# A change to a kernel

A Trainium2 kernel in raw Bass. Each change is traced through the code before it is run; then its result is given, and at the end why.

## The inputs

From the reference program:

~~~python
D_MODEL = 1024
BATCH = 1
SEQ = 256
DEPTH = 2
N_MIXERS = 2
N_ATTN_LAYERS = (DEPTH + 1) // 2
N_GDN_LAYERS = DEPTH // 2
D_FF = 2816
NORM_EPS = 1e-6
ATTN_Q_HEADS = 16
ATTN_KV_HEADS = 4
ATTN_HEAD_DIM = 64
ATTN_GROUP = ATTN_Q_HEADS // ATTN_KV_HEADS
WINDOW = 128
ATTN_BLOCK = 128
ROPE_DIM = ATTN_HEAD_DIM // 4
ROPE_THETA = 500000.0
ATTN_Q_W = ATTN_Q_HEADS * ATTN_HEAD_DIM
ATTN_KV_W = ATTN_KV_HEADS * ATTN_HEAD_DIM
ATTN_IN = ATTN_Q_W + 2 * ATTN_KV_W
GDN_HEADS = 8
GDN_DK = 128
GDN_DV = 128
GDN_CONV = 4
GDN_CHUNK = 64
GDN_QK_W = GDN_HEADS * GDN_DK
GDN_V_W = GDN_HEADS * GDN_DV
GDN_CONV_W = 2 * GDN_QK_W + GDN_V_W
GDN_IN = GDN_CONV_W + GDN_V_W + 2 * GDN_HEADS
kernel_name = "hybrid_swa_sink_gdn_macaron"
_drawn_inputs = setup_inputs
def setup_inputs(seed: int = 0) -> dict:
    key = jax.random.key(seed)
    ks = jax.random.split(key, 24)
    f32 = jnp.float32
    def nrm(k, shape, fan_in):
        return jax.random.normal(k, shape, f32) * (fan_in ** -0.5)
    def gain(k, shape):
        return 1.0 + 0.05 * jax.random.normal(k, shape, f32)
    x = jax.random.normal(ks[0], (BATCH, SEQ, D_MODEL), f32)
    positions = (jnp.arange(SEQ, dtype=jnp.int32)[None, :]
                 + jax.random.randint(ks[1], (BATCH, 1), 0, 4096, dtype=jnp.int32))
    dt = jnp.exp(jax.random.uniform(ks[17], (N_GDN_LAYERS, GDN_HEADS), f32, np.log(1e-3), np.log(1e-1)))
    return {
        "x": x,
        "positions": positions,
        "ffn1_norm": gain(ks[2], (DEPTH, D_MODEL)),
        "ffn1_w_gate_up": nrm(ks[3], (DEPTH, D_MODEL, 2 * D_FF), D_MODEL),
        "ffn1_w_down": nrm(ks[4], (DEPTH, D_FF, D_MODEL), D_FF),
        "mix_norm": gain(ks[5], (DEPTH, D_MODEL)),
        "ffn2_norm": gain(ks[6], (DEPTH, D_MODEL)),
        "ffn2_w_gate_up": nrm(ks[7], (DEPTH, D_MODEL, 2 * D_FF), D_MODEL),
        "ffn2_w_down": nrm(ks[8], (DEPTH, D_FF, D_MODEL), D_FF),
        "attn_w_in": nrm(ks[9], (N_ATTN_LAYERS, D_MODEL, ATTN_IN), D_MODEL),
        "attn_b_in": 0.02 * jax.random.normal(ks[10], (N_ATTN_LAYERS, ATTN_IN), f32),
        "attn_sinks": jax.random.normal(ks[11], (N_ATTN_LAYERS, ATTN_Q_HEADS), f32),
        "attn_w_out": nrm(ks[12], (N_ATTN_LAYERS, ATTN_Q_W, D_MODEL), ATTN_Q_W),
        "attn_b_out": 0.02 * jax.random.normal(ks[13], (N_ATTN_LAYERS, D_MODEL), f32),
        "gdn_w_in": nrm(ks[14], (N_GDN_LAYERS, D_MODEL, GDN_IN), D_MODEL),
        "gdn_conv_w": nrm(ks[15], (N_GDN_LAYERS, GDN_CONV, GDN_CONV_W), GDN_CONV),
        "gdn_A_log": jnp.log(jax.random.uniform(ks[16], (N_GDN_LAYERS, GDN_HEADS), f32, 1.0, 16.0)),
        "gdn_dt_bias": dt + jnp.log(-jnp.expm1(-dt)),
        "gdn_norm_w": gain(ks[18], (N_GDN_LAYERS, GDN_DV)),
        "gdn_w_out": nrm(ks[19], (N_GDN_LAYERS, GDN_V_W, D_MODEL), GDN_V_W),
        "final_norm": gain(ks[20], (D_MODEL,)),
    }
def setup_inputs(seed=0):
    import zlib
    import numpy as np
    out = dict(_drawn_inputs(seed))
    spreads = {}
    factors = {'gdn_norm_w': 2.681}
    for name, (base, spread) in spreads.items():
        noise = np.random.default_rng([zlib.crc32(name.encode()), seed]).standard_normal(out[name].shape)
        drawn = base * np.exp(spread * noise) if base else spread * noise
        out[name] = __import__('jax').numpy.asarray(drawn.astype(out[name].dtype))
    for name, factor in factors.items():
        out[name] = (out[name] * factor).astype(out[name].dtype)
    return out
~~~

## The kernel

This version passes the check below. Parts that the changes do not touch are left out, as marked.

~~~python
from contextlib import ExitStack
import numpy as np
import concourse.bass as bass
from concourse import mybir
ALU = mybir.AluOpType
# ... lines 6 to 11 stand in the diff
D = 1024
SEQ = 256
TT = SEQ // P
KT = D // P
# ... lines 16 to 19 left out
BANK = 512
UNIT = 2048
RING = 4
HQ, HKV, DH = 16, 4, 64
PAIRS = HQ // 2
# ... lines 25 to 47 left out
E_FFN, E_ATT, E_GDN = [0, 2, 3, 5], 1, 4
GDN_COLS = [part * D + g * HG * DK for g in range(NG) for part in range(4)]
ATT_COLS = [D, 0, BANK]
A_LOADS = G_LOADS = 4
GATE_G = 7
NORM_ROWS, CONV_ROWS = 2 * 3 * KT, CONV * 3 * D // P
# ... lines 54 to 60 stand in the diff
RESIDUAL_UNIT = [U_ATT, U_FFN[1], U_FFN[2], U_GDN, U_FFN[3], U_END]
PHASE_UNIT = [U_FFN[0], U_ATT, U_FFN[1], U_FFN[2], U_GDN, U_FFN[3]]
POOL_UNITS = [U_GDN + 5 + 2 * n for n in range(4 * NG)]
def splits(u):
# ... lines 65 to 69 left out
FILLS = [f for i in range(0, len(ITEMS), 2)
         for f in ([(i, i + 1)] if ITEMS[i][0] == 0 else [(i,), (i + 1,)])]
ITEM_FILL = [n for n, items in enumerate(FILLS) for _ in items]
STEPS = len(ITEMS) + 3
PROBS = 4
Q_BIAS_STEP, Q_STEP = 4, 5
FIRST_FILLS = 6
Q_FILL = FIRST_FILLS + sum(items[-1] + 2 <= Q_STEP for items in FILLS)
FILL_NO = [FIRST_FILLS + n + (2 if items[-1] + 2 > Q_STEP else 0) for n, items in enumerate(FILLS)]
OUTS = [(c, t) for c in range(2) for t in range(TT)]
OUT_LAST = [max(i for i, (t1, p) in enumerate(ITEMS) if t1 == t and p // HALF_PAIRS == c) for c, t in OUTS]
OUT_PV = [ITEM_FILL[i] + 1 for i in OUT_LAST]
# ... lines 82 to 93 left out
def build(nc, x, positions, ffn1_norm, ffn1_w_gate_up, ffn1_w_down, mix_norm, ffn2_norm,
# ... lines 95 to 97 left out
    with ctx:
        def sb(name, shape, dt=F32, where=ctx):
            return where.enter_context(nc.sbuf_tensor(name, shape, dt))
        def sem(name):
            return ctx.enter_context(nc.semaphore(name))
        x_sb = sb("x_sb", [P, TT, D])
        xT_hi = sb("xT_hi", [P, KT, SEQ], F32R)
        xT_lo = sb("xT_lo", [P, KT, SEQ], F32R)
        w_raw = [sb(f"w_raw{i}", [P, UNIT]) for i in range(RING)]
        w_hi = [sb(f"w_hi{i}", [P, UNIT], F32R) for i in range(RING)]
        w_lo = [sb(f"w_lo{i}", [P, UNIT], F32R) for i in range(RING)]
        y_sb = sb("y_sb", [P, TT, D])
        ident = sb("ident", [P, P])
# ... lines 111 to 126 left out
        with ExitStack() as att_mem:
            a_oT_hi = sb("a_oT_hi", [P, KT, SEQ], F32R, att_mem)
            a_oT_lo = sb("a_oT_lo", [P, KT, SEQ], F32R, att_mem)
            b_in = sb("b_in", [P, 3 * BANK], F32, att_mem)
            b_out = sb("b_out", [P, D], F32, att_mem)
            sink = sb("sink", [P, HQ], F32, att_mem)
            nsink = sb("nsink", [P, HQ], F32, att_mem)
            k_pad = [sb(f"k_pad{t}", [P, HKV, 2, P], F32, att_mem) for t in range(TT)]
# ... lines 135 to 141 stand in the diff
            sm_nmax = sb("sm_nmax", [P, TT * PAIRS, 2], F32, att_mem)
            sm_off = sb("sm_off", [P, TT * PAIRS, 2], F32, att_mem)
            sm_sink = sb("sm_sink", [P, TT * PAIRS, 2], F32, att_mem)
            sm_sum = sb("sm_sum", [P, TT * PAIRS, 2], F32, att_mem)
            sm_total = sb("sm_total", [P, TT * PAIRS, 2], F32, att_mem)
            sm_inv = sb("sm_inv", [P, TT * PAIRS, 2], F32, att_mem)
            pos_i = sb("pos_i", [P, TT], I32, att_mem)
            pos_f = sb("pos_f", [P, TT], F32, att_mem)
            invf = sb("invf", [P, 8, ROT], F32, att_mem)
            ang = sb("ang", [P, 2, TT, 8 * ROT], F32, att_mem)
            turns = sb("turns", [P, 2, TT, 8 * ROT], F32, att_mem)
            sincos = sb("sincos", [P, 2, TT, 8, ROT], F32, att_mem)
            rot = [sb(f"rot{i}", [P, 8, ROT], F32, att_mem) for i in range(4)]
# ... lines 155 to 183 left out
        bank = [ctx.enter_context(nc.psum_tensor(f"bank{i}", [P, BANK], F32)) for i in range(8)]
        ENTER_BANKS = [4, 2]
        ACC = [(6, 7), (0, 1)]
        GATE_UP = [(6, 7), (0, 1), (2, 3)]
# ... lines 188 to 193 stand in the diff
        unit_done = sem("unit_done")
        x_loaded = [sem(f"x_loaded{t}") for t in range(TT)]
        rows_loaded = sem("rows_loaded")
        conv_loaded = sem("conv_loaded")
# ... lines 198 to 219 left out
        a_mask = sem("a_mask")
# ... lines 221 to 226 left out
        q_biased = sem("q_biased")
        k_rot = sem("k_rot")
        v_both = sem("v_both")
        q_rot = sem("q_rot")
# ... lines 231 to 237 stand in the diff
        pv_done = sem("pv_done")
        o_hi_ready = sem("o_hi_ready")
        o_lo_ready = sem("o_lo_ready")
        g_loaded = sem("g_loaded")
# ... lines 242 to 300 left out
        def wait_split(eng, u0, i=0):
            if u0 in POOL_UNITS:
                eng.wait_ge(pool_split, splits(u0))
            else:
                eng.wait_ge(split_ready, splits(u0) + 4 * i)
        def block_columns(ap, b, odd):
            return ap.rearrange("p (n h b) -> p n h b", h=2, b=b)[:, :, odd, :]
        def looped(i):
            return not isinstance(i, int)
        block = ctx.enter_context(nc.Block())
        def raw_wait(u0, i):
            return 32 * (u0 // RING + 1) + 32 * i
        @block.sync
        def _(sp):
            def load(u0, i, src):
                if u0 >= RING or looped(i):
                    wait_split(sp, u0 - RING, i)
                for half in range(2):
                    dst, s = src(half)
                    sp.dma_start(dst(w_raw[u0 % RING]), s).then_inc(raw_loaded[u0 % RING], 16)
            def gate_up(u0, i, w, kh, c):
# ... lines 322 to 327 stand in the diff
            def columns(u0, w, kh, col):
                v = w.rearrange("(h s t p) n -> h s p t n", h=2, s=2, t=2, p=P)
                load(u0, 0, lambda s: (
                    lambda raw: raw[:, s * D:(s + 1) * D].rearrange("p (t n) -> p t n", t=2),
                    v[kh, s][:, :, col:col + BANK]))
            def ffn(f, w_gu, w_down):
                u = U_FFN[f]
                for kh in range(2):
                    gate_up(u + kh, 0, w_gu, kh, 0)
                def two_chunks(i):
                    for c in range(2):
                        for kh in range(2):
                            gate_up(u + 2 + 2 * c + kh, i, w_gu, kh, 2 * i + 1 + c)
# ... lines 341 to 346 stand in the diff
            ffn(0, ffn1_w_gate_up[0], ffn1_w_down[0])
            for n, col in enumerate(ATT_COLS):
                for kh in range(2):
                    columns(U_ATT + 2 * n + kh, attn_w_in[0], kh, col)
# ... lines 351 to 354 left out
            for n, col in enumerate(GDN_COLS):
                for kh in range(2):
                    columns(U_GDN + 2 * n + kh, gdn_w_in[0], kh, col)
# ... lines 358 to 360 left out
            for t in range(TT):
                sp.wait_ge(y_ready, t + 1)
                sp.dma_start(out[0, t * P:(t + 1) * P, :], y_sb[:, t, :]).then_inc(out_stored, 16)
            sp.wait_ge(out_stored, 16 * TT)
        @block.gpsimd
        def _(pool):
            steps = [0]
            def after(ins):
                steps[0] += 1
                ins.then_inc(pool_step, 1)
                pool.wait_ge(pool_step, steps[0])
            after(pool.memset(ident[:], 0.0))
            pool.affine_select(ident[:], ident[:], pattern=[[-1, P]], compare_op=ALU.not_equal, fill=1.0,
                               base=0, channel_multiplier=1).then_inc(ident_ready, 1)
            pool.wait_ge(unit_done, U_ATT)
            for t in range(TT):
# ... lines 377 to 382 stand in the diff
            pool.affine_select(score_mask[:, 1, :], score_mask[:, 1, :], pattern=[[-1, P]],
                               compare_op=ALU.is_ge, fill=MASKED, base=0,
                               channel_multiplier=1).then_inc(a_mask, 1)
            def rotate(v, t, heads):
# ... lines 387 to 392 left out
                after(pool.tensor_tensor(m[3], r1, sin, ALU.mult))
                pool.tensor_tensor(r1, m[0], m[1], ALU.subtract)
                return pool.tensor_tensor(r2, m[2], m[3], ALU.add)
            pool.wait_ge(rope_ready, 1)
            for t in range(TT):
                pool.wait_ge(k_row, t + 1)
                after(rotate(k_pad[t][:, :, 0, 0:DH], t, HKV))
                pool.tensor_copy(k_pad[t][:, :, 1, DH:P], k_pad[t][:, :, 0, 0:DH]).then_inc(k_rot, 1)
                pool.wait_ge(v_row, t + 1)
                pool.tensor_copy(v_pad[t][:, :, 1, DH:P], v_pad[t][:, :, 0, 0:DH]).then_inc(v_both, 1)
            for c in range(2):
                for t in range(TT):
                    pool.wait_ge(q_biased, 2 * c + t + 1)
                    rotate(y_sb[:, t, c * BANK:(c + 1) * BANK].rearrange("p (h d) -> p h d", d=DH), t,
                           BANK // DH).then_inc(q_rot, 1)
                    pool.wait_ge(q_rot, 2 * c + t + 1)
            pool.wait_ge(a_loaded, 16 * A_LOADS)
            for t in range(TT):
                pool.wait_ge(xT_psum, 4 * E_ATT + 4)
                pool.wait_ge(ssq_ready, TT * (E_ATT + 1))
                pool.tensor_tensor(x_sb[:, t, :], x_sb[:, t, :], b_out[:], ALU.add).then_inc(bias_added, 1)
# ... lines 414 to 445 left out
            def split_lo(u):
                pool.wait_ge(hi_ready, u + 1)
                pool.tensor_tensor(w_lo[u % RING][:], w_raw[u % RING][:], w_hi[u % RING][:].bitcast(F32),
                                   ALU.subtract).then_inc(pool_split, 1)
# ... lines 450 to 477 left out
        def _(act):
            steps = [0]
            def split_hi(u0, i=0):
                act.wait_ge(raw_loaded[u0 % RING], raw_wait(u0, i))
                if u0 >= RING:
                    act.wait_ge(unit_done, u0 - RING + 1 + 4 * i)
                act.activation(w_hi[u0 % RING][:], w_raw[u0 % RING][:], ACT.Copy).then_inc(hi_ready, 1)
            def square(e, t, src, junk):
                act.activation(junk, src, ACT.Square, accum_out=ssq[:, t:t + 1]).then_inc(ssq_ready, 1)
            def root(n, cols=slice(0, TT)):
                act.wait_ge(inv_ready, n)
                act.activation(rstd[:, cols], inv_ms[:, cols], ACT.Sqrt).then_inc(rstd_ready, 1)
            def enter_hi(e, ns=range(4)):
                for n in ns:
                    t, half = quarters(e)[n]
                    act.wait_ge(xT_psum, 4 * e + n + 1)
                    for j in range(4):
                        kt = 4 * half + j
                        z = act.activation(xT_hi[:, kt, t * P:(t + 1) * P],
                                           bank[ENTER_BANKS[t] + half][:, j * P:(j + 1) * P], ACT.Copy,
                                           scale=norm_cols[:, norm_col(e, kt):norm_col(e, kt) + 1])
                    z.then_inc(xT_hi_ready, 1)
            def hT_hi_part(f, j, i):
                act.wait_ge(hT_psum, NCH * f + j + 1 + 2 * i)
                act.activation(hT_hi[:, bass.ds((j + 2 * i) * BANK, BANK)], bank[4 + j % 2][:],
                               ACT.Copy).then_inc(hT_hi_ready, 1)
            def gate_chunk(f, j, i, before):
                u, c = U_FFN[f] + 2 * j, NCH * f + j
                act.wait_ge(unit_done, u + 2 + 4 * i)
                for t in range(TT):
                    if c >= 2 or looped(i):
                        act.wait_ge(h_ready, 2 * (c - 2) + t + 1 + 4 * i)
                    act.activation(silu_g[j % 2][:, t, :], bank[gu_banks(j)[t]][:, 0:FC], ACT.Silu,
                                   scale=rstd[:, t:t + 1]).then_inc(silu_ready, 1)
                split_hi(u + 4, i)
                if before:
                    hT_hi_part(f, j - 1, i)
                split_hi(u + 5, i)
# ... lines 516 to 525 stand in the diff
                    square(e, t, x_sb[:, t, :], y_sb[:, t, :])
                split_hi(u + RING - 1)
                if f == 3:
                    act.wait_ge(unit_done, U_FFN[3])
                    act.dma_start(final_w[:], final_norm.rearrange("(o n) -> o n", o=1).broadcast_to([P, D])
# ... lines 531 to 534 left out
                if f == 0:
                    act.wait_ge(cols_psum, 2)
                    act.activation(conv_cols[:], bank[5][:, 0:CONV_ROWS], ACT.Copy).then_inc(conv_cols_ready, 1)
                def two_chunks(i):
                    gate_chunk(f, 1, i, True)
                    gate_chunk(f, 2, i, True)
                rounds(act, f, two_chunks)
                for d in range(DOWN_UNITS - 1):
                    if u + GU_UNITS + d + RING < U_END:
# ... lines 544 to 557 stand in the diff
            act.dma_start(b_in[:], attn_b_in[0:1, :].broadcast_to([P, 3 * BANK])).then_inc(a_loaded, 16)
            act.dma_start(b_out[:], attn_b_out[0:1, :].broadcast_to([P, D])).then_inc(a_loaded, 16)
            act.dma_start(sink[:], attn_sinks[0:1, :].broadcast_to([P, HQ])).then_inc(a_loaded, 16)
            act.dma_start(pos_i[:], positions.rearrange("o (t p) -> p (o t)", p=P),
                          allow_slow_non_contiguous=True).then_inc(a_loaded, 16)
            for t in range(TT):
                square(E_ATT, t, x_sb[:, t, :], y_sb[:, t, :])
            split_hi(U_ATT + RING - 1)
# ... lines 566 to 569 left out
            def att_evac(f, dst, src):
                act.wait_ge(a_fill, f + 1)
                act.activation(dst, src, ACT.Copy).then_inc(a_evac, 1)
            split_hi(U_ATT + 4)
            split_hi(U_ATT + 5)
            for f in range(4):
                t, half = f // 2, f % 2
                att_evac(f, kzT[:, 2 * half:2 * half + 2, :, t * P:(t + 1) * P],
                         bank[4 + f % 2][:].rearrange("p (k e n) -> p k e n", k=2, e=2))
            split_hi(U_ATT + 6)
            def q_evac(c, f0):
                for t in range(TT):
                    att_evac(f0 + t, qT[:, 4 * c:4 * c + 4, t * P:(t + 1) * P],
                             bank[4 + (f0 + t) % 2][:].rearrange("p (k n) -> p k n", k=4))
            q_evac(0, 4)
            for s in range(STEPS + 1):
                if s < len(ITEMS):
                    t, p = ITEMS[s]
# ... lines 588 to 596 stand in the diff
                        if n >= 2:
                            act.wait_ge(pv_done, n - 1)
                        att_evac(FILL_NO[n], probT[n % 2][:], bank[4 + FILL_NO[n] % 2][:])
                if s == Q_STEP:
                    q_evac(1, Q_FILL)
                for n, (c, t) in enumerate(OUTS):
                    if s == OUT_STEP[n]:
                        act.wait_ge(pv_done, OUT_PV[n])
                        act.activation(a_oT_hi[:, 4 * c:4 * c + 4, t * P:(t + 1) * P],
                                       bank[2 * c + t][:].rearrange("p (k n) -> p k n", k=4),
                                       ACT.Copy).then_inc(o_hi_ready, 1)
            for n in range(7, 10):
                split_hi(U_ATT + n)
            for d in range(OUT_UNITS - 1):
                split_hi(U_ATT_OUT + d + RING)
# ... lines 612 to 614 left out
            for t in range(TT):
                act.wait_ge(resid_ready, 4 * (E_GDN - 1) + 2 * t + 2)
                square(E_GDN, t, x_sb[:, t, :], y_sb[:, t, :])
                root(RSTD_GDN + t + 1, slice(t, t + 1))
            enter_hi(E_GDN)
# ... lines 620 to 622 left out
            act.dma_start(head_vec[:, 0, :], gdn_A_log[0:1, :].broadcast_to([P, GH])).then_inc(g_loaded, 16)
            act.dma_start(head_vec[:, 1, :], gdn_dt_bias[0:1, :].broadcast_to([P, GH])).then_inc(g_loaded, 16)
            act.dma_start(norm_w[:], gdn_norm_w[0:1, :].broadcast_to([P, DK])).then_inc(g_loaded, 16)
# ... lines 626 to 628 left out
            act.activation(wba_hi[:, :, 0:2 * GH], wba[:], ACT.Copy).then_inc(wba_hi_ready, 1)
# ... lines 630 to 645 left out
            def squares(g, f, row, signal):
                t = f % 2
                act.wait_ge(g_fill, FILLS_G * g + f + 1)
                for h in range(HG):
                    z = act.activation(Lm[t][:, h, :], bank[4 + f % 2][:, h * DK:(h + 1) * DK], ACT.Square,
                                       accum_out=sc[:, row, t, h:h + 1])
                z.then_inc(signal, 1)
            def g_copy(g, f, dst):
                act.wait_ge(g_fill, FILLS_G * g + f + 1)
                act.activation(dst, bank[4 + f % 2][:].rearrange("p (h n) -> p h n", h=HG),
                               ACT.Copy).then_inc(g_evac_act, 1)
            def copy(ready, value, dst, b, signal):
                act.wait_ge(ready, value)
                act.activation(dst, bank[b][:].rearrange("p (h n) -> p h n", h=HG), ACT.Copy).then_inc(signal, 1)
            for g in range(NG):
                def b_and_a():
                    act.wait_ge(ba_psum, 1)
                    act.activation(ba_T[:], bank[6][:, 0:SEQ], ACT.Copy).then_inc(ba_ready, 1)
# ... lines 664 to 667 left out
                if g == 0:
                    act.wait_ge(gate_dve, 3)
                    act.activation(gates[:, 7], gates[:, 0], ACT.Exp, scale=-1.0).then_inc(gate_act, 1)
                    act.activation(gates[:, 8], gates[:, 6], ACT.Exp).then_inc(gate_act, 1)
                    act.activation(head_vec[:, 2, :], head_vec[:, 0, :], ACT.Exp).then_inc(gate_act, 1)
                    act.wait_ge(gate_act, 3)
                    act.activation(gates[:, 9], gates[:, 8], ACT.Ln, bias=1.0).then_inc(gate_act, 1)
                    act.wait_ge(gate_dve, 9)
                    act.activation(gates[:, 3], gates[:, 2], ACT.Exp).then_inc(gate_act, 1)
                    act.activation(gates[:, 4], gates[:, 5], ACT.Exp).then_inc(gate_act, 1)
# ... lines 678 to 683 left out
                for t in range(TT):
                    act.wait_ge(decay_diff, TT * g + t + 1)
                    act.activation(Lm[t][:], Lm[t][:], ACT.Exp, scale=-1.0).then_inc(decay_exp, 1)
# ... lines 687 to 715 left out
                for t in range(TT):
                    act.wait_ge(g_fill, FILLS_G * g + 12 + t + 1)
                    act.activation(g_oT_hi[:, HG * g:HG * (g + 1), t * P:(t + 1) * P],
                                   bank[4 + t][:].rearrange("p (h n) -> p h n", h=HG),
                                   ACT.Copy).then_inc(o_hi_ready, 1)
# ... lines 721 to 729 left out
        def _(dve):
            steps = [0]
            def after(ins):
                steps[0] += 1
                ins.then_inc(vec_step, 1)
                dve.wait_ge(vec_step, steps[0])
            def split_lo(u0, i=0):
                dve.wait_ge(hi_ready, u0 + 1 + 4 * i)
                dve.tensor_tensor(w_lo[u0 % RING][:], w_raw[u0 % RING][:], w_hi[u0 % RING][:].bitcast(F32),
                                  ALU.subtract).then_inc(split_ready, 1)
            def residual(e, n, factor):
# ... lines 741 to 745 left out
                dve.scalar_tensor_tensor(x_sb[:, t, half * BANK:(half + 1) * BANK], bank[ACC[t][half]][:],
                                         factor, x_sb[:, t, half * BANK:(half + 1) * BANK],
                                         ALU.mult, ALU.add).then_inc(resid_ready, 1)
            def enter_lo(e, n):
                t, half = quarters(e)[n]
                dve.wait_ge(xT_hi_ready, 4 * e + n + 1)
                for j in range(4):
                    kt = 4 * half + j
                    z = dve.scalar_tensor_tensor(
                        xT_lo[:, kt, t * P:(t + 1) * P], bank[ENTER_BANKS[t] + half][:, j * P:(j + 1) * P],
                        norm_cols[:, norm_col(e, kt):norm_col(e, kt) + 1],
                        xT_hi[:, kt, t * P:(t + 1) * P].bitcast(F32), ALU.mult, ALU.subtract)
                z.then_inc(xT_lo_ready, 1)
# ... lines 759 to 762 left out
            def hT_lo_part(f, j, i):
                dve.wait_ge(hT_hi_ready, NCH * f + j + 1 + 2 * i)
                at = bass.ds((j + 2 * i) * BANK, BANK)
                dve.tensor_tensor(hT_lo[:, at], bank[4 + j % 2][:], hT_hi[:, at].bitcast(F32),
                                  ALU.subtract).then_inc(hT_lo_ready, 1)
            def gate_chunk(f, j, i, before):
                u, c = U_FFN[f] + 2 * j, NCH * f + j
                for t in range(TT):
                    dve.wait_ge(silu_ready, 2 * c + t + 1 + 4 * i)
                    if t == 0 and (c >= 2 or looped(i)):
# ... lines 773 to 776 left out
                split_lo(u + 4, i)
                if before:
                    hT_lo_part(f, j - 1, i)
                split_lo(u + 5, i)
            def enter(e, factor, scaled=False):
                if scaled:
                    for t in range(TT):
                        for half in range(2):
                            residual(e, 2 * t + half, factor)
                        inverse_rms(TT * e + t + 1, slice(t, t + 1))
                        dve.wait_ge(rstd_ready, RSTD_GDN + t + 1)
                        dve.tensor_scalar(diag_rstd[:, t, :], ident[:], rstd[:, t:t + 1], None,
                                          ALU.mult).then_inc(diag_ready, 1)
                    for n in range(4):
                        enter_lo(e, n)
                    split_lo(PHASE_UNIT[e] + 2)
                else:
# ... lines 794 to 807 stand in the diff
                u = U_FFN[f]
                enter(E_FFN[f], factor)
                split_lo(u + RING - 1)
                dve.wait_ge(rstd_ready, RSTD_FFN[f])
# ... lines 812 to 815 left out
                rounds(dve, f, two_chunks)
                for d in range(DOWN_UNITS - 2):
                    if u + GU_UNITS + d + RING < U_END:
                        split_lo(u + GU_UNITS + d + RING)
# ... lines 820 to 826 stand in the diff
            dve.wait_ge(a_loaded, 16 * A_LOADS)
            dve.tensor_scalar(nsink[:], sink[:], -1.0, None, ALU.mult)
            for r in range(ROT):
                dve.memset(invf[:, :, r:r + 1], float(INV_FREQ[r]))
            after(dve.tensor_copy(pos_f[:], pos_i[:]))
# ... lines 832 to 834 left out
            after(z)
            after(dve.tensor_scalar(ang[:, 1], ang[:, 0], 0.0, None, ALU.add))
            dve.tensor_scalar(turns[:, 0], ang[:, 0], 1.0 / TWO_PI, None, ALU.mult)
            after(dve.tensor_scalar(turns[:, 1], ang[:, 1], 1.0 / TWO_PI, 0.25, ALU.mult, ALU.add))
            after(dve.tensor_scalar(turns[:], turns[:], ROUND, None, ALU.add))
            after(dve.tensor_scalar(turns[:], turns[:], ROUND, None, ALU.subtract))
            for part in TURN:
                after(dve.scalar_tensor_tensor(ang[:], turns[:], -part, ang[:], ALU.mult, ALU.add))
            after(dve.tensor_scalar(ang[:, 1], ang[:, 1], TWO_PI / 4, None, ALU.add))
# ... lines 844 to 847 left out
            for t in range(TT):
                for dst, col, signal in ((k_pad, 0, k_row), (v_pad, HKV * DH, v_row)):
                    dve.scalar_tensor_tensor(
                        dst[t][:, :, 0, 0:DH], bank[ATT_BANKS[0][t]][:, col:col + HKV * DH].rearrange(
                            "p (h d) -> p h d", d=DH), rstd[:, t:t + 1],
                        b_in[:, D + col:D + col + HKV * DH].rearrange("p (h d) -> p h d", d=DH),
                        ALU.mult, ALU.add).then_inc(signal, 1)
            split_lo(U_ATT + 4)
            split_lo(U_ATT + 5)
            def q_bias(c):
                dve.wait_ge(unit_done, U_ATT + 4 + 2 * c)
                for t in range(TT):
                    dve.scalar_tensor_tensor(y_sb[:, t, c * BANK:(c + 1) * BANK], bank[ATT_BANKS[1 + c][t]][:], rstd[:, t:t + 1],
                                             b_in[:, c * BANK:(c + 1) * BANK], ALU.mult,
# ... lines 862 to 883 stand in the diff
                if 0 < s <= len(ITEMS):
                    i = s - 1
                    t, p = ITEMS[i]
                    keys = (t + 1) * P
                    dve.wait_ge(exp_done, i + 1)
                    after(dve.tensor_tensor(sm_total[:, i, :], sm_sum[:, i, :], sm_sink[:, i, :], ALU.add))
                    after(dve.reciprocal(sm_inv[:, i, :], sm_total[:, i, :]))
                    for h in range(2):
                        z = dve.tensor_scalar(prob[i % PROBS][:, h, 0:keys], prob[i % PROBS][:, h, 0:keys],
# ... lines 893 to 896 left out
                for n, (c, t) in enumerate(OUTS):
                    if s == OUT_STEP[n]:
                        dve.wait_ge(o_hi_ready, n + 1)
                        dst = slice(t * P, (t + 1) * P)
                        dve.tensor_tensor(a_oT_lo[:, 4 * c:4 * c + 4, dst],
                                          bank[2 * c + t][:].rearrange("p (k n) -> p k n", k=4),
                                          a_oT_hi[:, 4 * c:4 * c + 4, dst].bitcast(F32),
                                          ALU.subtract).then_inc(o_lo_ready, 1)
            for n in range(7, 10):
                split_lo(U_ATT + n)
            for d in range(OUT_UNITS - 2):
                split_lo(U_ATT_OUT + d + RING)
# ... lines 909 to 915 left out
            dve.tensor_tensor(wba_lo[:, :, 0:2 * GH], wba[:], wba_hi[:, :, 0:2 * GH].bitcast(F32),
                              ALU.subtract).then_inc(wba_ready, 1)
# ... lines 918 to 943 left out
            for g in range(NG):
                hs = slice(HG * g, HG * (g + 1))
                conv(g, 0)
                if g == 0:
# ... lines 948 to 955 left out
                    dve.wait_ge(gate_dve, gate(dve.tensor_scalar(gates[:, 7], gates[:, 7], 1.0, None, ALU.add)))
# ... lines 957 to 1007 left out
                for t in range(TT):
# ... lines 1009 to 1011 left out
                    dve.scalar_tensor_tensor(X[t][:], X[t][:], -1.0,
                                             ident[:].unsqueeze(1).broadcast_to([P, HG, P]),
                                             ALU.mult, ALU.add).then_inc(X_ready, 1)
# ... lines 1015 to 1020 left out
                for n, b in enumerate(LEVELS):
# ... lines 1022 to 1026 left out
                    for t in range(TT):
                        if n < nl - 1:
                            dve.wait_ge(Z_psum, TT * ((nl - 1) * g + n) + t + 1)
                            dve.tensor_tensor(block_columns(flat(X[t]), b, 0), block_columns(flat(X[t]), b, 0),
                                              narrow(Z_BANK[t], b), ALU.subtract).then_inc(X_ready, 1)
                        else:
                            dve.wait_ge(ZT_psum, TT * g + t + 1)
                            dve.tensor_tensor(
                                block_columns(flat(XT[t]), b, 1)[0:b], block_columns(flat(XT[t]), b, 1)[0:b],
                                narrow(ZT_BANK[t], b)[0:b], ALU.subtract).then_inc(XT_ready, 1)
# ... lines 1037 to 1045 left out
                dve.tensor_tensor(Lm[1][:].rearrange("p h n -> p (h n)"),
                                  Lm[1][:].rearrange("p h n -> p (h n)"), bank[O_BANK[1]][:],
                                  ALU.add).then_inc(O_ready, 1)
# ... lines 1049 to 1061 left out
                for t in range(TT):
                    dve.wait_ge(o_hi_ready, 4 + TT * g + t + 1)
                    dst = slice(t * P, (t + 1) * P)
                    dve.tensor_tensor(g_oT_lo[:, HG * g:HG * (g + 1), dst],
                                      bank[4 + t][:].rearrange("p (h n) -> p h n", h=HG),
                                      g_oT_hi[:, HG * g:HG * (g + 1), dst].bitcast(F32),
                                      ALU.subtract).then_inc(o_lo_ready, 1)
# ... lines 1069 to 1074 left out
            for t in range(TT):
                inverse_rms(TT * 6 + t + 1, slice(t, t + 1))
                dve.wait_ge(rstd_ready, RSTD_FINAL + t + 1)
                dve.scalar_tensor_tensor(y_sb[:, t, :], x_sb[:, t, :], rstd[:, t:t + 1], final_w[:],
                                         ALU.mult, ALU.mult).then_inc(y_ready, 1)
        @block.tensor
        def _(pe):
# ... lines 1082 to 1085 left out
            def xT(kt, t):
                at = slice(t * P, (t + 1) * P)
                return xT_hi[:, kt, at], xT_lo[:, kt, at]
            def ring(u0, at):
                return w_hi[u0 % RING][:, at], w_lo[u0 % RING][:, at]
            def enter(e, n):
                t, half = quarters(e)[n]
                if e == 0:
                    pe.wait_ge(x_loaded[t], 16)
                elif e == E_GDN:
                    pe.wait_ge(diag_ready, t + 1)
                else:
                    pe.wait_ge(resid_ready, 4 * (e - 1) + n + 1)
                for j in range(4):
                    kt = 4 * half + j
                    dst = bank[ENTER_BANKS[t] + half][:, j * P:(j + 1) * P]
                    src = x_sb[:, t, kt * P:(kt + 1) * P]
                    if e == E_GDN:
                        z = pe.matmul(dst, src, diag_rstd[:, t, :], start=True, stop=True)
                    else:
# ... lines 1106 to 1121 stand in the diff
                if j and (c >= 2 or looped(i)):
                    pe.wait_ge(h_ready, 2 * (c - 1) + 4 * i)
                for kh in range(2):
                    in_unit(u + kh, i, kh, gu_banks(j), E_FFN[f] if j == 0 else None)
            def h_transposes(f, j, i):
                c = NCH * f + j
                pe.wait_ge(h_ready, 2 * c + 2 + 4 * i)
                for k in range(2):
                    for t in range(TT):
                        z = pe.transpose(bank[4 + j % 2][:, k * SEQ + t * P:k * SEQ + (t + 1) * P],
                                         h_row[j % 2][:, t, k * P:(k + 1) * P], ident[:])
                z.then_inc(hT_psum, 1)
            def out_unit(u0, d, n, operand, ready, e):
                wait_split(pe, u0 + d)
                for m, (t, half) in enumerate(quarters(e)):
                    ready(2 * d, t)
                    for j in range(2):
                        kt = 2 * d + j
# ... lines 1140 to 1151 stand in the diff
                        enter(e, m)
            def hT(kt, t):
                at = slice(kt * SEQ + t * P, kt * SEQ + (t + 1) * P)
                return hT_hi[:, at], hT_lo[:, at]
            def ffn(f, e_next):
                gate_chunk(f, 0, 0)
                if f == 0:
                    pe.wait_ge(conv_loaded, 16)
                    pe.transpose(bank[5][:, 0:CONV_ROWS], conv_rows[:],
                                 ident[0:CONV_ROWS, 0:CONV_ROWS]).then_inc(cols_psum, 1)
# ... lines 1162 to 1174 left out
            pe.transpose(bank[0][:, 0:NORM_ROWS], norm_rows[:], ident[0:NORM_ROWS, 0:NORM_ROWS]).then_inc(cols_psum, 1)
            for n in range(2):
                enter(0, n)
# ... lines 1178 to 1182 left out
            def a_fill4(f, sources):
                b = a_bank(f)
                for n, s in enumerate(sources):
                    z = pe.transpose(b[:, n * P:(n + 1) * P], s, ident[:])
                z.then_inc(a_fill, 1)
            def q_part(ms):
                for m in ms:
                    kh, t, j = m // 8, m // 4 % 2, m % 4
                    if m % 8 == 0:
                        wait_split(pe, U_ATT + 4 + kh)
                    z = products(bank[ATT_BANKS[2][t]][:], xT(4 * kh + j, t),
                                 ring(U_ATT + 4 + kh, slice(j * BANK, (j + 1) * BANK)),
                                 start=(kh == 0 and j == 0), stop=(kh == 1 and j == 3))
                    if m % 8 == 7:
                        z.then_inc(unit_done, 1)
            def q_fills(c, f):
                for t in range(TT):
                    pe.wait_ge(q_rot, 2 * c + t + 1)
                    a_fill4(f + t, [y_sb[:, t, c * BANK + m * P:c * BANK + (m + 1) * P] for m in range(4)])
            for n in range(2):
                for kh in range(2):
                    in_unit(U_ATT + 2 * n + kh, 0, kh, ATT_BANKS[n], E_ATT if n == 0 else None)
            for t in range(TT):
                pe.wait_ge(k_rot, t + 1)
                for half in range(2):
                    a_fill4(2 * t + half, [k_pad[t][:, 2 * half + m // 2, m % 2, :] for m in range(4)])
                q_part(range(4 * t, 4 * t + 4))
# ... lines 1210 to 1225 stand in the diff
                    t, p = ITEMS[items[0]]
                    if items[-1] == s - 2:
                        pe.wait_ge(prob_ready, items[-1] + 1)
                        if t == 0:
                            a_fill4(FILL_NO[n], [prob[i % PROBS][:, h, 0:P] for h in range(2) for i in items])
                        else:
                            a_fill4(FILL_NO[n], [prob[items[0] % PROBS][:, h, b * P:(b + 1) * P]
# ... lines 1233 to 1235 left out
                for n, items in enumerate(FILLS):
                    t, p = ITEMS[items[0]]
                    if items[-1] == s - 3:
                        pe.wait_ge(a_evac, FILL_NO[n] + 1)
# ... lines 1240 to 1253 left out
            def att_o(kt, t):
                at = slice(t * P, (t + 1) * P)
# ... lines 1256 to 1275 left out
            def channel_unit(u0, kh, banks, e=None):
                wait_split(pe, u0)
                if e is not None:
                    pe.wait_ge(xT_lo_ready, 4 * e + quarters(e).index((TT - 1, kh)) + 1)
# ... lines 1280 to 1405 left out
            def gdn_o(kt, t):
                at = slice(t * P, (t + 1) * P)
# ... lines 1408 to 1433 left out
~~~

## The check

Each version is built for the chip and then run in the instruction-level simulator with its race detector on. The run must end, and the outputs must be finite and agree with the reference within bounds. A version can fail by a data race, a semaphore race, a deadlock, NaN or inf, wrong values, a read of memory that it has not written, or a refusal by the build. The simulator fills memory that was never written with NaN and refuses most reads of bytes that still belong to an earlier tile.

## Change 1, to the kernel above

~~~diff
--- before.py
+++ after.py
@@ -6,6 +6,7 @@
 ACT = mybir.ActivationFunctionType
 F32 = mybir.dt.float32
 F32R = mybir.dt.float32r
+BF16 = mybir.dt.bfloat16
 I32 = mybir.dt.int32
 AX = mybir.AxisListType.X
 P = 128
@@ -54,7 +55,7 @@
 def norm_col(e, kt):
     return (e % 3) * 2 * KT + (e // 3) * KT + kt
 def quarters(e):
-    if e in (E_GDN, 6):
+    if e in (0, E_GDN, 6):
         return [(t, half) for t in range(TT) for half in range(2)]
     return [(t, half) for half in range(2) for t in range(TT)]
 RSTD_FFN, RSTD_ATT, RSTD_GDN, RSTD_FINAL = [1, 3, 4, 7], 2, 4, 7
@@ -135,7 +136,8 @@
             v_pad = [sb(f"v_pad{t}", [P, HKV, 2, P], F32, att_mem) for t in range(TT)]
             kzT = sb("kzT", [P, HKV, 2, SEQ], F32, att_mem)
             qT = sb("qT", [P, PAIRS, SEQ], F32, att_mem)
-            score_mask = sb("score_mask", [P, 2, P], F32, att_mem)
+            score_mask = sb("score_mask", [P, 2, P], BF16, att_mem)
+            ident_bf = sb("ident_bf", [P, P], BF16, att_mem)
             prob = [sb(f"prob{i}", [P, 2, SEQ], F32, att_mem) for i in range(PROBS)]
             probT = [sb(f"probT{i}", [P, BANK], F32, att_mem) for i in range(2)]
             sm_max = sb("sm_max", [P, TT * PAIRS, 2], F32, att_mem)
@@ -188,6 +190,8 @@
         def gu_banks(j):
             return GATE_UP[0] if j == 0 else GATE_UP[1] if j % 2 else GATE_UP[2]
         raw_loaded = [sem(f"raw_loaded{i}") for i in range(RING)]
+        first_hi = sem("first_hi")
+        first_split = sem("first_split")
         hi_ready = sem("hi_ready")
         split_ready = sem("split_ready")
         pool_split = sem("pool_split")
@@ -231,7 +235,6 @@
         a_fill = sem("a_fill")
         a_evac = sem("a_evac")
         score_done = sem("score_done")
-        score_read = sem("score_read")
         max_ready = sem("max_ready")
         exp_done = sem("exp_done")
         prob_ready = sem("prob_ready")
@@ -322,6 +325,8 @@
                 v = w.rearrange("(h t p) (g c n) -> h g c p t n", h=2, t=4, p=P, g=2, c=NCH)
                 load(u0, i, lambda g: (
                     lambda raw: raw[:].rearrange("p (t g n) -> p t g n", t=4, g=2)[:, :, g, :], v[kh, g, c]))
+                if u0 == 0:
+                    load_x(1)
             def rows(u0, w, d):
                 v = w.rearrange("(d t p) n -> d t p n", t=2, p=P)
                 load(u0, 0, lambda t: (lambda raw: raw[:, t * D:(t + 1) * D], v[d, t]))
@@ -341,6 +346,9 @@
                 rounds(sp, f, two_chunks)
                 for d in range(DOWN_UNITS):
                     rows(u + GU_UNITS + d, w_down, d)
+            def load_x(t):
+                sp.dma_start(x_sb[:, t, :], x[0, t * P:(t + 1) * P, :]).then_inc(x_loaded[t], 16)
+            load_x(0)
             for n, w in enumerate([ffn1_norm, mix_norm, ffn2_norm]):
                 sp.dma_start(norm_rows[n * 2 * KT:(n + 1) * 2 * KT, :],
                              w.rearrange("l (t p) -> (l t) p", p=P)).then_inc(rows_loaded, 16)
@@ -377,6 +385,7 @@
                 pool.memset(k_pad[t][:], 0.0)
                 z = pool.memset(v_pad[t][:], 0.0)
             z.then_inc(a_zero, 1)
+            pool.tensor_copy(ident_bf[:], ident[:])
             after(pool.memset(score_mask[:], 0.0))
             pool.affine_select(score_mask[:, 0, :], score_mask[:, 0, :], pattern=[[1, P]],
                                compare_op=ALU.is_gt, fill=MASKED, base=0, channel_multiplier=-1)
@@ -516,10 +525,9 @@
             def ffn(f):
                 e, u = E_FFN[f], U_FFN[f]
                 if f == 0:
-                    enter_hi(e, range(2))
-                    split_hi(1)
-                    enter_hi(e, range(2, 4))
-                    split_hi(2)
+                    enter_hi(e, range(1, 4))
+                    for n in range(1, 3):
+                        split_hi(n)
                 else:
                     enter_hi(e)
                 for t in range(TT):
@@ -544,14 +552,17 @@
                         split_hi(u + GU_UNITS + d + RING)
                     if d == 0:
                         hT_hi_part(f, NCH - 1, 0)
-            for t in range(TT):
-                act.dma_start(x_sb[:, t, :], x[0, t * P:(t + 1) * P, :]).then_inc(x_loaded[t], 16)
             act.dma_start(conv_rows[:],
                           gdn_conv_w[0].rearrange("j (t p) -> (j t) p", p=P)).then_inc(conv_loaded, 16)
             act.wait_ge(cols_psum, 1)
             act.activation(norm_cols[:], bank[0][:, 0:NORM_ROWS], ACT.Copy).then_inc(cols_ready, 1)
             act.wait_ge(cols_ready, 1)
-            split_hi(0)
+            act.wait_ge(raw_loaded[0], raw_wait(0, 0))
+            for j in range(4):
+                at = slice(j * BANK, (j + 1) * BANK)
+                act.activation(w_hi[0][:, at], w_raw[0][:, at], ACT.Copy).then_inc(first_hi, 1)
+                if j == 0:
+                    enter_hi(0, range(1))
             ffn(0)
             enter_hi(E_ATT)
             act.wait_ge(unit_done, U_ATT)
@@ -588,9 +599,11 @@
                     keys = (t + 1) * P
                     pr = prob[s % PROBS]
                     act.wait_ge(max_ready, s + 1)
+                    if s >= PROBS:
+                        act.wait_ge(a_fill, FILL_NO[ITEM_FILL[s - PROBS]] + 1)
                     for h in range(2):
-                        act.activation(pr[:, h, 0:keys], pr[:, h, 0:keys], ACT.Exp,
-                                       bias=sm_nmax[:, s, h:h + 1], accum_out=sm_sum[:, s, h:h + 1])
+                        act.activation(pr[:, h, 0:keys], bank[6 + s % 2][:, h * keys:(h + 1) * keys], ACT.Exp,
+                                       scale=DH ** -0.5, bias=sm_nmax[:, s, h:h + 1], accum_out=sm_sum[:, s, h:h + 1])
                     act.activation(sm_sink[:, s, :], sm_off[:, s, :], ACT.Exp).then_inc(exp_done, 1)
                 for n, items in enumerate(FILLS):
                     if items[-1] == s - 2:
@@ -794,14 +807,14 @@
                     if e:
                         for n in range(3):
                             residual(e, n, factor)
-                    enter_lo(e, 0)
+                        enter_lo(e, 0)
                     enter_lo(e, 1)
-                    if e == 0:
-                        split_lo(1)
                     if e:
                         residual(e, 3, factor)
                     enter_lo(e, 2)
                     enter_lo(e, 3)
+                    if e == 0:
+                        split_lo(1)
                     split_lo(PHASE_UNIT[e] + 2)
                     inverse_rms(TT * (e + 1))
             def ffn(f, factor):
@@ -820,7 +833,13 @@
                     if d == 0:
                         hT_lo_part(f, NCH - 1, 0)
             dve.wait_ge(cols_ready, 1)
-            split_lo(0)
+            for j in range(4):
+                at = slice(j * BANK, (j + 1) * BANK)
+                dve.wait_ge(first_hi, j + 1)
+                dve.tensor_tensor(w_lo[0][:, at], w_raw[0][:, at], w_hi[0][:, at].bitcast(F32),
+                                  ALU.subtract).then_inc(first_split, 1)
+                if j == 0:
+                    enter_lo(0, 0)
             ffn(0, None)
             enter(E_ATT, 0.5)
             split_lo(U_ATT + RING - 1)
@@ -862,22 +881,14 @@
                                              ALU.add).then_inc(q_biased, 1)
             q_bias(0)
             split_lo(U_ATT + 6)
-            dve.wait_ge(a_mask, 1)
             for s in range(STEPS + 1):
                 if s < len(ITEMS):
                     t, p = ITEMS[s]
                     keys = (t + 1) * P
-                    pr = prob[s % PROBS][:, :, 0:keys]
-                    mask = score_mask[:, 1, :] if t == 0 else score_mask[:].rearrange("p b k -> p (b k)")
                     dve.wait_ge(score_done, s + 1)
-                    if s >= PROBS:
-                        dve.wait_ge(a_fill, FILL_NO[ITEM_FILL[s - PROBS]] + 1)
-                    dve.scalar_tensor_tensor(pr, bank[6 + s % 2][:, 0:2 * keys].rearrange("p (h k) -> p h k", h=2),
-                                             DH ** -0.5, mask.unsqueeze(1).broadcast_to([P, 2, keys]),
-                                             ALU.mult, ALU.add).then_inc(score_read, 1)
-                    dve.wait_ge(score_read, s + 1)
-                    after(dve.tensor_reduce(sm_max[:, s, :], pr, AX, ALU.max))
-                    after(dve.scalar_tensor_tensor(sm_nmax[:, s, :], sm_max[:, s, :], -1.0,
+                    after(dve.tensor_reduce(sm_max[:, s, :], bank[6 + s % 2][:, 0:2 * keys].rearrange(
+                        "p (h k) -> p h k", h=2), AX, ALU.max))
+                    after(dve.scalar_tensor_tensor(sm_nmax[:, s, :], sm_max[:, s, :], -DH ** -0.5,
                                                    nsink[:, 2 * p:2 * p + 2], ALU.mult, ALU.min))
                     dve.tensor_tensor(sm_off[:, s, :], sink[:, 2 * p:2 * p + 2], sm_nmax[:, s, :],
                                       ALU.add).then_inc(max_ready, 1)
@@ -1106,16 +1117,21 @@
                         z = pe.transpose(dst, src, ident[:])
                 z.then_inc(xT_psum, 1)
             def in_unit(u0, i, kh, banks, e=None):
-                wait_split(pe, u0, i)
+                if u0 or looped(i):
+                    wait_split(pe, u0, i)
                 for t in range(TT):
                     if e is not None:
                         pe.wait_ge(xT_lo_ready, 4 * e + quarters(e).index((t, kh)) + 1)
                     for j in range(4):
+                        if u0 == 0 and not looped(i) and t == 0:
+                            pe.wait_ge(first_split, j + 1)
                         z = products(bank[banks[t]][:], xT(4 * kh + j, t), ring(u0, slice(j * BANK, (j + 1) * BANK)),
                                      start=(kh == 0 and j == 0), stop=(kh == 1 and j == 3))
+                        if e == 0 and kh == 0 and t == 0 and j >= 2:
+                            enter(e, j)
                     if t == TT - 1:
                         z.then_inc(unit_done, 1)
-                    if e is not None and kh == 0:
+                    if e and kh == 0:
                         enter(e, 2 + t)
             def gate_chunk(f, j, i):
                 u, c = U_FFN[f] + 2 * j, NCH * f + j
@@ -1140,12 +1156,13 @@
                         z = products(bank[ACC[t][half]][:], operand(kt, t),
                                      ring(u0 + d, slice(j * D + half * BANK, j * D + (half + 1) * BANK)),
                                      start=(kt == 0), stop=(kt == 2 * n - 1))
+                        if d == n - 1 and m == 2 and j == 0 and e not in (E_GDN, 6):
+                            enter(e, 0)
                     if m == 3:
                         z.then_inc(unit_done, 1)
                     elif d == n - 1:
                         z.then_inc(acc_done, 1)
                         if m == 2 and e not in (E_GDN, 6):
-                            enter(e, 0)
                             enter(e, 1)
                 if d == n - 1 and e == E_GDN:
                     for m in range(4):
@@ -1210,16 +1227,19 @@
             q_fills(0, 4)
             q_part(range(8, 10))
             pe.wait_ge(v_both, TT)
+            pe.wait_ge(a_mask, 1)
             for s in range(STEPS):
                 if s < len(ITEMS):
                     t, p = ITEMS[s]
                     pe.wait_ge(a_evac, FIRST_FILLS if p < HALF_PAIRS else Q_FILL + 2)
                     if s >= 2:
-                        pe.wait_ge(score_read, s - 1)
+                        pe.wait_ge(exp_done, s - 1)
                     keys = (t + 1) * P
-                    pe.matmul(bank[6 + s % 2][:, 0:2 * keys].rearrange("p (h k) -> p h k", h=2),
-                              qT[:, p, t * P:(t + 1) * P], kzT[:, p // 2, :, 0:keys],
-                              start=True, stop=True).then_inc(score_done, 1)
+                    both = bank[6 + s % 2][:, 0:2 * keys].rearrange("p (h k) -> p h k", h=2)
+                    mask = score_mask[:, 1 - t:2, :].rearrange("p b k -> p (b k)")
+                    pe.matmul(both, ident_bf[:], mask.unsqueeze(1).broadcast_to([P, 2, keys]), start=True, stop=False)
+                    pe.matmul(both, qT[:, p, t * P:(t + 1) * P], kzT[:, p // 2, :, 0:keys],
+                              start=False, stop=True).then_inc(score_done, 1)
                 if s < 3:
                     q_part(range(10 + 2 * s, 12 + 2 * s))
                 for n, items in enumerate(FILLS):
~~~

### Trace

1. The hunks in order.
- A BF16 alias is added, and `quarters(0)` becomes t-major.
- `score_mask` turns bf16 (512 B a partition) and `ident_bf` (256 B) is new, so the region shrinks by 256 B.
- Semaphores `first_hi` and `first_split` are added; `score_read` goes.
- Sync issues the x loads: `load_x(0)` early, `load_x(1)` after unit 0.
- Pool copies `ident` to `ident_bf`.
- ACT: unit 0 is split in four column pieces with `then_inc(first_hi, 1)`, `enter_hi(0, range(1))` between them; `split_hi(0)` is removed. Exp reads banks 6/7 with scale and waits `a_fill`.
- DVE: four pieces with `then_inc(first_split, 1)`; `split_lo(0)` is removed; `split_lo(1)` moves; the mask add goes and the max reads PSUM.
- PE: `in_unit` skips `wait_split` for unit 0 and waits `first_split`; `enter` calls move; a mask matmul with `ident_bf` precedes the score matmul; the waits become `exp_done` and `a_mask`.

2. Does the x load still arrive? Each `x_loaded[t]` gets one DMA of 16, and `enter(0, n)` waits 16 for its t. `load_x` is bound before `ffn(0, ...)` calls `gate_up`, and only unit 0 has `u0 == 0`. It closes.

3. The phase-0 order. `quarters(0)` is (0,0),(0,1),(1,0),(1,1). PE issues enters 0 and 1, then enters 2 and 3 after pieces j=2 and j=3 of unit 0, kh=0, t=0. That product needs `xT_lo_ready` 1, which DVE gives with `enter_lo(0, 0)` after piece 0, and ACT gives the hi after its piece 0. For t=1 the index is 2, so the wait is 3; ACT and DVE reach quarter 2 without needing any product beyond the enters. DVE's `enter` for e=0 starts at `enter_lo(e, 1)`, since `enter_lo(e, 0)` now sits under `if e:`. Piece j waits `first_split >= j + 1`. It closes.

4. Is the mask legal and ready? `ident_bf` and `score_mask` are both bf16, the output is an fp32 bank, and 2*256 = 512 columns fit one bank. `start=True` covers the same columns that the score matmul then adds onto, which the Trainium skill's PSUM page gives as the accumulation rule. For t=0, `score_mask[:, 1:2, :]` is the 128 keys; for t=1, both blocks. Pool writes `ident_bf` before the waited `after(memset)`, and `a_mask` comes on a later instruction than that; PE waits it. The pool's read of `ident` stands behind `unit_done >= U_ATT`, long after the PE used `ident`. It closes.

5. Do the score banks stay ordered? DVE reads bank 6+s%2 after `score_done`, ACT after `max_ready`, and PE rewrites at s+2 behind `exp_done >= s + 1`, incremented after both Exp reads. The scaling agrees: nmax = min(-0.125*max, -sink), and Exp uses 0.125*score + nmax. The reuse of `prob` for s>=4 waits the fill of item s-4; that fill's evacuation came at ACT step s-1 or before, so no cycle there. It closes.

6. What counts came with the removed `split_hi(0)` and `split_lo(0)`? Each added 1: `split_hi` does `.then_inc(hi_ready, 1)` and `split_lo` does `.then_inc(split_ready, 1)`. The replacements add only to `first_hi` and `first_split`. The waits `dve.wait_ge(hi_ready, u0 + 1 + 4 * i)`, `pool.wait_ge(hi_ready, u + 1)` and `split_ready, splits(u0)` are unchanged; the body of `splits` is left out but is not in the diff. So after `split_hi(u)`, `hi_ready` is u rather than u+1, and `split_lo(u)` is released only by `split_hi(u+1)`. Likewise a waiter for unit u's split, for u outside `POOL_UNITS`, is released only by the next `split_lo` on DVE.

7. Does that lag stop the start? ACT does `split_hi` 1, 2, 3 (hi_ready 1, 2, 3). DVE `split_lo(1)` waits 2 and `split_lo(2)` waits 3; split_ready becomes 2. PE unit 1 waits 2 and runs. `split_lo(3)` waits 4, given by `split_hi(4)` in ACT's chunk 0, which needs `unit_done` 2. Sync's load of unit 4 waits for split 1, met by `split_lo(1)`. Then `split_lo(5)` waits 6, from `split_hi(6)` in chunk 1, behind `unit_done >= 4`; PE unit 3 needs split_ready 4, which `split_lo(4)` gave. `split_lo(7)` waits `split_hi(8)` behind `unit_done >= 6`, and unit 5 needs split 6, given by `split_lo(6)`. FFN 0's chunks therefore run on, one split late.

8. Attention, with the same lag. Write A for U_ATT. PE's K/V units need splits of A to A+3, met by `split_lo(A+1)` to `split_lo(A+4)`; ACT's `split_hi(A+4)` and `split_hi(A+5)` release DVE as far as `split_lo(A+4)`. DVE next reaches `split_lo(A+5)`, waiting for `hi_ready >= A + 6`, which is now the increment of `split_hi(A+6)`.

9. Where does ACT issue that? After `for f in range(4): ... att_evac(f, ...)`. `att_evac(2)` waits `a_fill >= 3`. PE gives `a_fill` 3 in the t=1 trip of the `k_rot` loop, but the t=0 trip ends with `q_part(range(0, 4))`, whose m=0 does `wait_split(pe, U_ATT + 4)`. With unit 0's increment missing, that value is reached only when `split_lo(A+5)` increments.

10. The ring closes: PE waits for DVE's `split_lo(A+5)`; DVE waits for ACT's `split_hi(A+6)`; ACT waits for PE's `a_fill` 3. In the old code `split_lo(A+4)` alone released PE. Could a pool increment help? `wait_split` uses `pool_split` only for `POOL_UNITS`, all from U_GDN + 5 on, so no.

11. Could the same deficit show as a race first? All the waits are `wait_ge` and the increments on each semaphore come from one in-order engine, so a missing increment only delays. The moved `enter(e, 0)` in `out_unit` waits `resid_ready` for a part already in `acc_done` of m=0, and writes bank 4, apart from the ACC banks. Nothing there precedes the stall.

12. Forecast: the mask and softmax rewrite holds up in the printed lines. The lost unit 0 increments of `hi_ready` and `split_ready` are certain on every schedule and stop three engines at the second query unit of attention; even without that ring, the last unit's `split_lo` would wait for a count that never comes. A deadlock is forecast.

Verdict before the run: it deadlocks (chance of passing: 4 in 100).

### Result

The version deadlocked.

~~~text
DeadlockException: Deadlock detected!
simulate(): machine quiescent with 53 timeline(s) still parked — deadlock:
  core 0 I-188: parked on SemWait { wait: SyncWait { sync_type: semaphore, id: 107, ant_name: Some("split_ready"), wait_mode: sem_ge_imm, wait_value: Some(36), wait_reg: None }, receive_overhead_ns: 0 }
  core 0 I-2103: parked on SemWait { wait: SyncWait { sync_type: semaphore, id: 106, ant_name: Some("hi_ready"), wait_mode: sem_ge_imm, wait_value: Some(37), wait_reg: None }, receive_overhead_ns: 7 }
  core 0 I-4019: parked on SemWait { wait: SyncWait { sync_type: semaphore, id: 107, ant_name: Some("split_ready"), wait_mode: sem_ge_imm, wait_value: Some(36), wait_reg: None }, receive_overhead_ns: 29 }
[cut]
~~~

## Trying a fix

Step 6 found it: unit 0 no longer increments `hi_ready` or `split_ready`. The parked 37 on `hi_ready` is `split_lo(36)`; the two 36s on `split_ready` are likely waits for unit 35. The ring therefore closes earlier than step 10 put it. Piece 3 must supply both counts.

~~~diff
--- before.py
+++ after.py
@@ -561,5 +561,6 @@
             for j in range(4):
                 at = slice(j * BANK, (j + 1) * BANK)
-                act.activation(w_hi[0][:, at], w_raw[0][:, at], ACT.Copy).then_inc(first_hi, 1)
+                act.activation(w_hi[0][:, at], w_raw[0][:, at], ACT.Copy).then_inc(
+                    first_hi if j < 3 else hi_ready, 1)
                 if j == 0:
                     enter_hi(0, range(1))
@@ -836,7 +837,10 @@
             for j in range(4):
                 at = slice(j * BANK, (j + 1) * BANK)
-                dve.wait_ge(first_hi, j + 1)
+                if j < 3:
+                    dve.wait_ge(first_hi, j + 1)
+                else:
+                    dve.wait_ge(hi_ready, 1)
                 dve.tensor_tensor(w_lo[0][:, at], w_raw[0][:, at], w_hi[0][:, at].bitcast(F32),
-                                  ALU.subtract).then_inc(first_split, 1)
+                                  ALU.subtract).then_inc(first_split if j < 3 else split_ready, 1)
                 if j == 0:
                     enter_lo(0, 0)
@@ -1125,5 +1129,8 @@
                     for j in range(4):
                         if u0 == 0 and not looped(i) and t == 0:
-                            pe.wait_ge(first_split, j + 1)
+                            if j < 3:
+                                pe.wait_ge(first_split, j + 1)
+                            else:
+                                wait_split(pe, u0)
                         z = products(bank[banks[t]][:], xT(4 * kh + j, t), ring(u0, slice(j * BANK, (j + 1) * BANK)),
                                      start=(kh == 0 and j == 0), stop=(kh == 1 and j == 3))
~~~

Piece 3 now gives unit 0's one count on `hi_ready` and on `split_ready`, so every later wait regains its old number, while pieces 0 to 2 still release PE early. Each waiter follows the new semaphore for piece 3, and later increments come from the same engine. The remaining risk is a fault in the attention code that the deadlock hid, such as the bf16 mask matmul or the PSUM reads; those waits appear sound. Chance of passing: 88 in 100.

The patched version passed the check.

The pass confirms that the two missing increments were the fault, and that the score rewrite and the phase-0 order hold under this check; the patched version was not run on a chip, and no hunk was tested alone. The patch cures the fault. Pieces 0 to 2 keep their early release, and nothing of the change is given up. That the 36s belong to unit 35 rests on the left-out body of `splits`.

## Why change 1 failed

The code sets the rule: `hi_ready` and `split_ready` are absolute counts over the whole stream of units, so each unit has to add its one increment to `hi_ready`, and each unit outside `POOL_UNITS` its one to `split_ready`. Before the change `split_hi(0)` and `split_lo(0)` did that for unit 0.

ACT is held before `split_hi(U_ATT + 4)`, likely in left-out lines, on work that DVE does after `split_lo(U_ATT + RING - 1)`. A chip would hang as well; the Trainium skill's page on hangs names unsatisfiable semaphore waits as a cause.

The trace in hindsight. The forecast was right, and step 6 decided it; the place of the stall was wrong.

Step 8, "DVE next reaches `split_lo(A+5)`": with A = 33 DVE is parked at `split_lo(A+3)`, which waits for 37; A+6 would be 39. Its "K/V units need splits of A to A+3" is also false: A and A+1 load column D, while A+2 and A+3 are query columns. Its "release DVE as far as `split_lo(A+4)`" did not come about: ACT never made the increment of `split_hi(A+4)`.

Step 10, "PE waits for DVE's `split_lo(A+5)`": PE's parked value, 36, is likely unit A+2. Its "DVE waits for ACT's `split_hi(A+6)`" is false: the 37 that DVE waits for is now the increment of `split_hi(A+4)`. Its "ACT waits for PE's `a_fill` 3" is false too: with `hi_ready` short of 37, ACT has not got past `split_hi(U_ATT + 4)`, which stands before `att_evac(2)`.

Step 12, "at the second query unit of attention": it is likely the first, A+2.

Step 8 skipped left-out ACT lines before `split_hi(U_ATT + 4)`.

To carry over. When a change gives one unit of a counted stream its own semaphores, check that it still makes the increments that later absolute waits count, or that those waits are renumbered. When placing the stall, turn unit names into numbers and allow for left-out lines between two increments.
